# A change to a kernel

A Trainium2 kernel in Tile for eight cores. Each change is traced through the code before it is run; then its result is given, and at the end why.

## The inputs

From the reference program:

~~~python
D_MODEL = 1024
BATCH = 1
SEQ = 1024
DEPTH = 2
N_A_LAYERS = DEPTH // 2
N_B_LAYERS = DEPTH - N_A_LAYERS
HEAD_DIM = 64
MIX_WIDTH = D_MODEL
MEM_HEADS = 4
MEM_WIDTH = MEM_HEADS * HEAD_DIM
N_MEM = 256
LRU_WIDTH = MIX_WIDTH - MEM_WIDTH
LRU_BLOCKS = 6
LRU_BLOCK = LRU_WIDTH // LRU_BLOCKS
CONV_WIDTH = 4
LRU_C = 8.0
SWA_Q_HEADS = (MIX_WIDTH - MEM_WIDTH) // HEAD_DIM
SWA_KV_HEADS = 4
SWA_GROUP = SWA_Q_HEADS // SWA_KV_HEADS
KV_WIDTH = SWA_KV_HEADS * HEAD_DIM
WINDOW = 128
BLOCK = 128
ROPE_DIM = HEAD_DIM // 4
ROPE_THETA = 500000.0
D_FF = -(-8 * D_MODEL // (3 * 256)) * 256
A_IN_WIDTH = 2 * LRU_WIDTH + MEM_WIDTH
B_IN_WIDTH = SWA_Q_HEADS * HEAD_DIM + MEM_WIDTH
EPS = 1e-6
NEG_INF = -1e30
kernel_name = "hybrid_rglru_swa_sink_yoco"
_drawn_inputs = setup_float32
def setup_float32(seed: int = 0) -> dict:
    key = jax.random.key(0)
    ks = jax.random.split(key, 24)
    def nrm(k, shape, scale):
        return jax.random.normal(k, shape, dtype=jnp.float32) * scale
    def gain(k, shape):
        return 1.0 + 0.05 * jax.random.normal(k, shape, dtype=jnp.float32)
    u = jax.random.uniform(ks[14], (N_A_LAYERS, LRU_WIDTH), dtype=jnp.float32,
                           minval=0.81, maxval=0.998)
    a0 = jnp.sqrt(u)
    lru_lambda = jnp.log(a0) - jnp.log1p(-a0)
    return {
        "x": nrm(ks[0], (BATCH, SEQ, D_MODEL), 1.0),
        "mem": nrm(ks[1], (BATCH, N_MEM, D_MODEL), 1.0),
        "norm_mix_pre": gain(ks[2], (DEPTH, D_MODEL)),
        "norm_mix_post": gain(ks[3], (DEPTH, D_MODEL)),
        "norm_ffn_pre": gain(ks[4], (DEPTH, D_MODEL)),
        "norm_ffn_post": gain(ks[5], (DEPTH, D_MODEL)),
        "mem_norm": gain(ks[6], (D_MODEL,)),
        "w_mem_kv": nrm(ks[7], (DEPTH, D_MODEL, 2 * MEM_WIDTH), D_MODEL ** -0.5),
        "w_in_a": nrm(ks[8], (N_A_LAYERS, D_MODEL, A_IN_WIDTH), D_MODEL ** -0.5),
        "conv_w": nrm(ks[9], (N_A_LAYERS, CONV_WIDTH, LRU_WIDTH), CONV_WIDTH ** -0.5),
        "conv_b": nrm(ks[10], (N_A_LAYERS, LRU_WIDTH), 0.02),
        "w_gate_r": nrm(ks[11], (N_A_LAYERS, LRU_BLOCKS, LRU_BLOCK, LRU_BLOCK), LRU_BLOCK ** -0.5),
        "b_gate_r": nrm(ks[12], (N_A_LAYERS, LRU_WIDTH), 0.02),
        "w_gate_i": nrm(ks[13], (N_A_LAYERS, LRU_BLOCKS, LRU_BLOCK, LRU_BLOCK), LRU_BLOCK ** -0.5),
        "b_gate_i": nrm(ks[15], (N_A_LAYERS, LRU_WIDTH), 0.02),
        "lru_lambda": lru_lambda,
        "norm_kv": gain(ks[16], (D_MODEL,)),
        "w_kv_shared": nrm(ks[17], (D_MODEL, 2 * KV_WIDTH), D_MODEL ** -0.5),
        "w_in_b": nrm(ks[18], (N_B_LAYERS, D_MODEL, B_IN_WIDTH), D_MODEL ** -0.5),
        "sinks": nrm(ks[19], (N_B_LAYERS, SWA_Q_HEADS), 1.0),
        "w_out": nrm(ks[20], (DEPTH, MIX_WIDTH, D_MODEL), MIX_WIDTH ** -0.5),
        "w_ffn_in": nrm(ks[21], (DEPTH, D_MODEL, 2 * D_FF), D_MODEL ** -0.5),
        "w_ffn_out": nrm(ks[22], (DEPTH, D_FF, D_MODEL), D_FF ** -0.5),
    }
def setup_float32(seed=0):
    import zlib
    import numpy as np
    out = dict(_drawn_inputs(seed))
    spreads = {}
    factors = {'mem_norm': 2.816, 'b_gate_r': 8.0, 'b_gate_i': 7.689, 'sinks': 18.023, 'norm_kv': 7.444}
    for name, (base, spread) in spreads.items():
        noise = np.random.default_rng([zlib.crc32(name.encode()), seed]).standard_normal(out[name].shape)
        drawn = base * np.exp(spread * noise) if base else spread * noise
        out[name] = __import__('jax').numpy.asarray(drawn.astype(out[name].dtype))
    for name, factor in factors.items():
        out[name] = (out[name] * factor).astype(out[name].dtype)
    return out
def setup_inputs():
    return {k: jnp.asarray(v).astype(jnp.bfloat16) for k, v in setup_float32(0).items()}
~~~

## The kernel

This version passes the check below.

~~~python
from contextlib import ExitStack
import numpy as np
import ml_dtypes
from concourse import bass, mybir
from concourse.libnrt import PhysicalAddress
from concourse.replica_groups import get_dma_mask_from_physical, logical_to_physical_core_id
BF = mybir.dt.bfloat16
F32 = mybir.dt.float32
ALU = mybir.AluOpType
ACTF = mybir.ActivationFunctionType
AX = mybir.AxisListType
POOL = mybir.EngineType.Pool
G8 = [list(range(8))]
EPS = 1e-6
D = 1024
FF = 2816
FH = FF // 2
GROUPS = [(0, 4), (4, 4), (8, 3)]
def input_shard_spec():
    return {}
def _consts():
    bf = ml_dtypes.bfloat16
    ident = np.eye(128, dtype=np.float32).astype(bf)
    per = np.zeros((8, 128, 80), np.float32)
    for r in range(8):
        p, h = r // 2, r % 2
        for b in range(3):
            for s in range(8):
                on = 1.0 if (s % 2 == h and s < 2 * p) else 0.0
                i = b * 8 + s
                if s == 0:
                    per[r, :, i] = 0.0
                    per[r, :, 24 + i] = 0.0
                else:
                    per[r, :, i] = on
                    per[r, :, 24 + i] = 1.0 - on
                per[r, :, 48 + i] = on
        per[r, :, 72] = 0.5 if p == 0 else 0.0
        per[r, :, 73] = 1.0 if p > 0 else 0.0
        per[r, :, 74] = 1.0 - h
        per[r, :, 75] = float(h)
    q = np.arange(128)[:, None]
    c = np.arange(256)[None, :]
    rel = q + 128 - c
    ok = (rel >= 0) & (rel < 128)
    mask = np.zeros((8, 128, 256), np.float32)
    for r in range(8):
        o = ok & ((r > 0) | (c >= 128))
        mask[r] = np.where(o, 0.0, -1e30)
    inv = 1.0 / (500000.0 ** (np.arange(0, 16, 2, dtype=np.float32) / np.float32(16)))
    ang = np.arange(1024, dtype=np.float32)[:, None] * inv[None, :].astype(np.float32)
    cs, sn = np.cos(ang), np.sin(ang)
    rope = np.concatenate([cs, cs, sn, sn], axis=1).astype(np.float32)
    return ident, per, mask.astype(bf), rope
def kernel(tc, ins, outs):
    nc = tc.nc
    ident_np, per_np, mask_np, rope_np = _consts()
    c_ident = nc.inline_tensor(ident_np, name="c_ident")
    c_per = nc.inline_tensor(per_np, name="c_per")
    c_mask = nc.inline_tensor(mask_np, name="c_mask")
    c_rope = nc.inline_tensor(rope_np, name="c_rope")
    pid = nc.sync.partition_id()
    hh = pid % 2
    pp = pid // 2
    es = ExitStack()
    const = es.enter_context(tc.sbuf_pool(name="const", bufs=1))
    wts = es.enter_context(tc.sbuf_pool(name="wts", bufs=1))
    ffw = es.enter_context(tc.sbuf_pool(name="ffw", bufs=1))
    act = es.enter_context(tc.sbuf_pool(name="act", bufs=1))
    rcv = es.enter_context(tc.sbuf_pool(name="rcv", bufs=1))
    psA = es.enter_context(tc.psum_pool(name="psA", bufs=8))
    def bankA(name="bA"):
        return psA.tile([128, 512], F32, name=name, tag="bA")
    def bankAh(name="bAh"):
        return psA.tile([128, 1024], BF, name=name, tag="bA")
    def mm(out, l, r, start, stop, **k):
        return nc.tensor.matmul(out, lhsT=l, rhs=r, start=start, stop=stop, **k)
    SYNC = mybir.DependencyInfo(mybir.DependencyClass.Sync, mybir.DependencyReason.DATA)
    def behind(i, j):
        tc.add_manual_dep(i.ins, j.ins.name, SYNC, reason="pace loads")
    recent = []
    def ld(out, in_, pace=0, after=None):
        i = nc.sync.dma_start(out=out, in_=in_)
        if pace and len(recent) >= pace:
            behind(i, recent[-pace])
        if after is not None:
            behind(i, after)
        recent.append(i)
        return i
    carry_g = rcv.tile([128, 8, 6], F32, name="carry_g")
    rmix = rcv.tile([128, 2, D], BF, name="rmix")
    rhn = [rcv.tile([128, 8, 128], BF, name=f"rhn{l}") for l in range(2)]
    rff = [rcv.tile([128, D], BF, name=f"rff{l}") for l in range(2)]
    rkv = rcv.tile([128, 768], BF, name="rkv")
    rout = rcv.tile([128, 8, D], BF, name="rout")
    rdum = rcv.tile([128, 24], BF, name="rdum")
    mes = ExitStack()
    ma = mes.enter_context(tc.sbuf_pool(name="mixa", bufs=1))
    warm = const.tile([128, 1], F32, name="warm")
    nc.vector.memset(warm[:], 0.0)
    nc.scalar.preload_act_table_set("natural_log_exp_and_others")
    wz = const.tile([128, 512], BF, name="wz")
    nc.vector.memset(wz[:], 0.0)
    x2 = ma.tile([128, 2, D], BF, name="x2", tag="x2")
    xh = act.tile([128, D], BF, name="xh", tag="ho")
    xs = ins["x"][0]
    for t in range(2):
        ld(x2[:, t, :], xs[bass.ds(pp * 256 + t * 128, 128), :])
    ld(xh[0:3, :], xs[bass.ds((pp * 256 + 1021) % 1024, 3), :])
    sc = nc.scalar.dma_start
    ident = const.tile([128, 128], BF, name="ident")
    sc(out=ident[:], in_=c_ident[:, :])
    vA = const.tile([16, 128], BF, name="vA")
    vB = const.tile([56, 128], BF, name="vB")
    vC = const.tile([24, 128], BF, name="vC")
    sc(out=vA[:], in_=ins["norm_mix_pre"].rearrange("l (k p) -> (l k) p", p=128))
    sc(out=vB[0:24, :], in_=ins["conv_w"][0].rearrange("j (b p) -> (j b) p", p=128))
    gq = nc.gpsimd.dma_start
    for i, n in enumerate(["conv_b", "b_gate_r", "b_gate_i", "lru_lambda"]):
        gq(out=vB[24 + 6 * i:30 + 6 * i, :], in_=ins[n][0].rearrange("(b p) -> b p", p=128))
    gq(out=vB[48:56, :], in_=ins["mem_norm"].rearrange("(k p) -> k p", p=128))
    gq(out=vC[0:16, :], in_=ins["norm_ffn_pre"].rearrange("l (k p) -> (l k) p", p=128))
    gq(out=vC[16:24, :], in_=ins["norm_kv"].rearrange("(k p) -> k p", p=128))
    wA = wts.tile([128, 8, 1024], BF, name="wA0", tag="wA")
    wina = ins["w_in_a"][0].rearrange("(k p) c -> p k c", p=128)
    for kh in range(2):
        ld(wA[:, kh * 4:kh * 4 + 4, 0:384], wina[:, kh * 4:kh * 4 + 4, bass.ds(hh * 384, 384)])
    per = const.tile([128, 80], F32, name="per")
    ld(per[:], c_per[bass.ds(pid, 1), :, :].rearrange("o p c -> p (o c)"))
    wg = wts.tile([128, 2, 3, 128], BF, name="wg")
    ld(wg[:, 0], ins["w_gate_r"][0][bass.ds(hh * 3, 3)].rearrange("b i j -> i b j"))
    ld(wg[:, 1], ins["w_gate_i"][0][bass.ds(hh * 3, 3)].rearrange("b i j -> i b j"))
    mem = [act.tile([128, D], BF, name=f"mem{t}", tag="xn", bufs=2) for t in range(2)]
    for t in range(2):
        ld(mem[t][:], ins["mem"][0][t * 128:(t + 1) * 128, :])
    ld(wA[:, :, 384:768], wina[:, :, bass.ds(768 + hh * 384, 384)])
    wmkv = ins["w_mem_kv"]
    wmk0 = wts.tile([128, 8, 2, 128], BF, name="wmk0")
    ld(wmk0[:, :, 0, :], wmkv[0].rearrange("(k p) c -> p k c", p=128)[:, :, bass.ds(hh * 128, 128)])
    ld(wA[:, :, 768:896], wina[:, :, bass.ds(1536 + hh * 128, 128)])
    ld(wmk0[:, :, 1, :], wmkv[0].rearrange("(k p) c -> p k c", p=128)[:, :, bass.ds(256 + hh * 128, 128)])
    wO = wts.tile([128, 8, D], BF, name="wO0", tag="wO")
    ld(wO[:, 0:3, :], ins["w_out"][0][bass.ds(hh * 384, 384), :].rearrange("(k p) c -> p k c", p=128))
    ld(wO[:, 3, :], ins["w_out"][0][bass.ds(768 + hh * 128, 128), :])
    xo = act.tile([128, D], BF, name="xo")
    ld(xo[:], xs[bass.ds(pid * 128, 128), :])
    wM = wts.tile([128, 8, 512], BF, name="wM0", tag="wM")
    ld(wM[:], wmkv[1].rearrange("(k p) c -> p k c", p=128))
    gpost = [None] * 4
    def load_gpost(i, after=None):
        g = const.tile([128, D], BF, name=f"gpost{i}", tag="gpost", bufs=2)
        ld(g[:], ins["norm_mix_post" if i % 2 == 0 else "norm_ffn_post"][i // 2:i // 2 + 1, :].broadcast_to([128, D]),
           pace=2, after=after)
        gpost[i] = g
    def load_win(l, after={}):
        win = ffw.tile([128, 8, 2, FH], BF, name=f"win{l}", tag="win")
        src = ins["w_ffn_in"][l].rearrange("(k p) c -> p k c", p=128)
        i = 0
        for (t0, n) in GROUPS:
            for g in range(2):
                for kh in range(4):
                    ld(win[:, kh * 2:kh * 2 + 2, g, t0 * 128:(t0 + n) * 128],
                       src[:, kh * 2:kh * 2 + 2, bass.ds(g * FF + hh * FH + t0 * 128, n * 128)], pace=3,
                       after=after.get(i))
                    i += 1
        return win
    def load_wout(l, after=None):
        wout = ffw.tile([128, 11, D], BF, name=f"wou{l}", tag="wou")
        srco = ins["w_ffn_out"][l][bass.ds(hh * FH, FH), :].rearrange("(k p) c -> p k c", p=128)
        for a in range(0, 11, 2):
            b = min(a + 2, 11)
            ld(wout[:, a:b, :], srco[:, a:b, :], pace=2, after=after)
        return wout
    identf = const.tile([128, 128], F32, name="identf")
    onesf = const.tile([128, 128], F32, name="onesf")
    nc.gpsimd.memset(onesf[:], 1.0)
    mhalf = const.tile([128, 1], F32, name="mhalf")
    nc.gpsimd.memset(mhalf[:], -0.5)
    nc.gpsimd.tensor_copy(identf[:], ident[:])
    zz = const.tile([128, 256], F32, name="zz")
    nc.gpsimd.memset(zz[:], 0.0)
    diag = const.tile([128, 12, 128], BF, name="diag")
    def columns(v, n, name):
        ps = bankAh()
        nc.tensor.transpose(ps[:, 0:n], v[:], ident[0:n, 0:n])
        o = const.tile([128, n], F32, name=name)
        nc.vector.tensor_copy(o[:], ps[:, 0:n])
        return o
    uid = [0]
    last_junk = [None]
    def sq_sum(src, n=128):
        uid[0] += 1
        ss = act.tile([128, 4], F32, name=f"ss{uid[0]}", tag="ss", bufs=4)
        junk = act.tile([128, D], BF, name=f"jk{uid[0]}", tag="jk", bufs=1)
        o = 0
        for i, s in enumerate(src):
            w = s.shape[-1]
            nc.scalar.activation(junk[0:n, o:o + w], s, ACTF.Square, accum_out=ss[0:n, i:i + 1])
            o += w
        last_junk[0] = junk
        return ss
    def rstd_of(src, n=128):
        ss = sq_sum(src, n)
        r = act.tile([128, 1], F32, name=f"rs{uid[0]}", tag="rs", bufs=8)
        c = ss[0:n, 0:1]
        if len(src) == 3:
            nc.gpsimd.tensor_scalar(c, c, ss[0:n, 1:2], None, op0=ALU.add)
        if len(src) == 1:
            nc.gpsimd.tensor_scalar(c, c, float(D * EPS), None, op0=ALU.add)
        else:
            m = len(src) - 1
            nc.gpsimd.tensor_scalar(c, c, ss[0:n, m:m + 1], float(D * EPS), op0=ALU.add, op1=ALU.add)
        nc.gpsimd.tensor_tensor(r[0:n], ss[0:n, 0:1], mhalf[0:n], op=ALU.pow)
        return r
    def transposed(xn, n=128):
        o = []
        for a, b in ((0, 5), (5, 8)):
            ps = bankAh()
            for k in range(a, b):
                nc.tensor.transpose(ps[:, (k - a) * n:(k - a + 1) * n], xn[0:n, k * 128:(k + 1) * 128], ident[0:n, 0:n])
            o.append(ps[:, 0:(b - a) * n].rearrange("p (k t) -> p k t", k=b - a))
        return o
    def gain_evac(out, ps, g):
        nc.vector.tensor_tensor(out, ps, g.unsqueeze(2).broadcast_to(list(ps.shape)), op=ALU.mult)
    def gain_evac2(out, ps, g, both=False):
        gain_evac(out[:, 0:5, :], ps[0], g[:, 0:5])
        if both:
            gain_evac(out[:, 5:8, :], ps[1], g[:, 5:8])
            return
        for k in range(5, 8):
            nc.scalar.activation(out[:, k, :], ps[1][:, k - 5, :], ACTF.Copy, scale=g[:, k:k + 1])
    def keep_warm(src, n):
        ps = bankA()
        for i in range(n):
            mm(ps[:, 0:src.shape[-1]], wz[:, 0:128], src, True, True)
    HALF = [slice(0, 512), slice(512, 1024)]
    PART = [slice(0, 640), slice(640, 1024)]
    TRI = [slice(0, 512), slice(512, 768), slice(768, 1024)]
    def post(l, halves, base, outs_, parts=HALF):
        r = rstd_of([halves(i) for i in range(len(parts))])
        gm = act.tile([128, D], F32, name=f"gm{l}", tag="pt", bufs=1)
        for i, s in enumerate(parts):
            nc.vector.scalar_tensor_tensor(gm[:, s], halves(i), 32.0, gpost[l][:, s], op0=ALU.mult, op1=ALU.mult)
        def write(o, which=(0, 1)):
            for s in [PART[i] for i in which]:
                nc.vector.scalar_tensor_tensor(o[:, s], gm[:, s], r[:], base[:, s], op0=ALU.mult, op1=ALU.add)
        for o in outs_:
            write(o)
        return write
    def normed2(h):
        r = rstd_of([h[:, s] for s in PART])
        keep_warm(last_junk[0][:, 512:1024], 6)
        uid[0] += 1
        r32 = act.tile([128, 1], F32, name=f"rr{uid[0]}", tag="rs", bufs=8)
        xn = act.tile([128, D], BF, name=f"xn{uid[0]}", tag="xn", bufs=2)
        nc.vector.tensor_scalar(xn[:, 0:640], h[:, 0:640], r[:], 32.0, op0=ALU.mult, op1=ALU.mult)
        nc.gpsimd.tensor_scalar(r32[:], r[:], 32.0, None, op0=ALU.mult)
        nc.scalar.activation(xn[:, 640:1024], h[:, 640:1024], ACTF.Copy, scale=r32[:])
        return xn
    with tc.collective(
        replica_groups=G8,
        shared_outs=[carry_g[:], rmix[:], rhn[0][:], rhn[1][:], rff[0][:], rff[1][:], rkv[:], rout[:], rdum[:]],
        sems=8,
    ) as cc:
        S_CAR, S_MIX, S_HN0, S_HN1, S_FF0, S_FF1, S_KV, S_OUT = cc.sems
        def share_engines(base, target, node, want):
            ph = [logical_to_physical_core_id(base + r, node, trn_type="TRN2") for r in range(8)]
            masks = [get_dma_mask_from_physical(ph[r], ph[target]) for r in range(8)]
            load = [0] * 16
            res = {}
            for r in sorted(range(8), key=lambda r: (bin(masks[r]).count("1"), r)):
                es_ = sorted((e for e in range(16) if masks[r] >> e & 1), key=lambda e: (load[e], e))[:want]
                for e in es_:
                    load[e] += 1
                res[r] = es_
            return res
        def p2p(sem, fn, n=256, eng=16, gather=False):
            for arm in tc.SwitchCoreId([POOL], n=n):
                lg = arm.logical
                rank = lg % 8
                ps = arm.pa.phys
                used = 0
                todo = fn(rank)
                transfers = []
                for (target, src, dst, *want_) in todo:
                    pd = logical_to_physical_core_id(lg - rank + target, arm.node_id_4 & 1, trn_type="TRN2")
                    free = get_dma_mask_from_physical(ps, pd) & ~used
                    want = want_[0] if want_ else eng // len(todo)
                    es_ = [e for e in range(16) if free >> e & 1][:want]
                    if gather:
                        es_ = share_engines(lg - rank, target, arm.node_id_4 & 1, want)[rank]
                    m = sum(1 << e for e in es_)
                    used |= m
                    pa = PhysicalAddress.from_phys(pd)
                    transfers.append(bass.RemoteDMATransfer(
                        dma_engine_mask=m, srcs=[src],
                        dsts=[bass.Dst(dst, rid=pa.rid, pnc=pa.pnc, write_sem=sem.sem)],
                        alu_op=bass.HOSTGEN_ALU_COPY))
                if transfers:
                    cc.remote_dma_fused(transfers)
        def mem_scores(pool, q_of, k_of, nm_):
            ps = [bankA() for b in range(2)]
            for c in range(2):
                for b in range(2):
                    mm(ps[b][:, c * 256:(c + 1) * 256], q_of(b, c), k_of(b, c), True, True)
            return ps
        def mem_soft(pool, ps, nm_, pr):
            nm = pool.tile([128, 4], F32, name=nm_ + "nm")
            for b in range(2):
                nc.vector.tensor_reduce(nm[:, 2 * b:2 * b + 2], ps[b][:].rearrange("p (u m) -> p u m", u=2), axis=AX.X,
                                        op=ALU.max, negate=True)
            sm = pool.tile([128, 4], F32, name=nm_ + "sm")
            for u in range(4):
                nc.scalar.activation(pr[:, u, :], ps[u // 2][:, (u % 2) * 256:(u % 2 + 1) * 256], ACTF.Exp,
                                     bias=nm[:, u:u + 1], accum_out=sm[:, u:u + 1])
            return pr, sm
        def mem_scale(pr, sm):
            nc.vector.reciprocal(sm[:], sm[:])
            for u in range(4):
                nc.vector.tensor_scalar(pr[:, u, :], pr[:, u, :], sm[:, u:u + 1], None, op0=ALU.mult)
        def mem_out(pr, pT, v_of, out_of):
            pt = bankAh()
            for u in range(4):
                for m in range(2):
                    i = u * 2 + m
                    nc.tensor.transpose(pt[:, i * 128:(i + 1) * 128], pr[:, u, m * 128:(m + 1) * 128], ident[:])
            nc.vector.tensor_copy(pT.rearrange("p a b -> p (a b)"), pt[:])
            po = bankA()
            for c in range(2):
                for b in range(2):
                    for m in range(2):
                        mm(po[b * 64:(b + 1) * 64, c * 128:(c + 1) * 128], v_of(b, c, m), pT[:, (b * 2 + c) * 2 + m, :],
                           m == 0, m == 1)
            nc.scalar.copy(out_of, po[:, 0:256])
        def rows_diag(rs, widths, name):
            out = []
            for i, (r, w) in enumerate(zip(rs, widths)):
                dg = ma.tile([128, 128], F32, name=f"{name}d{i}", tag="dg", bufs=3)
                nc.vector.tensor_scalar(dg[0:w, 0:w], identf[0:w, 0:w], r[0:w], 32.0, op0=ALU.mult, op1=ALU.mult)
                out.append(dg)
            return out
        def rows(dgs, widths):
            ps = bankA()
            o = 0
            for dg, w in zip(dgs, widths):
                mm(ps[:, o:o + w], onesf[0:w, :], dg[0:w, 0:w], True, True)
                o += w
            return ps
        man = tc.manual_schedule(engines={mybir.EngineType.PE, mybir.EngineType.DVE, mybir.EngineType.Activation, POOL})
        man.__enter__()
        pack = ffw.tile([128, 11, D], BF, name="pack", tag="wou")[:].rearrange("p a b -> p (a b)")
        hn = pack[:, 0:2080].rearrange("p (k t) -> p k t", k=8)
        xr = ma.tile([128, 3, 260], BF, name="xr")
        xc = ma.tile([128, 3, 256], BF, name="xc")
        memT = pack[:, 2080:4128].rearrange("p (k t) -> p k t", k=8)
        R0 = ma.tile([128, 260], F32, name="R0")
        keep_warm(wz[:], 9)
        rx = [None] * 3
        xt = []
        ssh = act.tile([128, 1], F32, name="ssh")
        jh = act.tile([128, D], F32, name="jh", tag="f")
        rx[0] = act.tile([128, 1], F32, name="rsh")
        nc.vector.scalar_tensor_tensor(jh[0:3, :], xh[0:3, :], 1.0, xh[0:3, :], op0=ALU.mult, op1=ALU.mult, accum_out=ssh[0:3, :])
        for t in range(2):
            rx[1 + t] = rstd_of([x2[:, t, :]])
            xt.append(transposed(x2[:, t, :]))
            if t == 0:
                vecA = columns(vA, 16, "vecA")
                g_mix = [vecA[:, 0:8], vecA[:, 8:16]]
                gain_evac2(hn[:, :, 3:131], xt[0], g_mix[0], both=True)
        nc.gpsimd.tensor_scalar(ssh[0:3, :], ssh[0:3, :], float(D * EPS), None, op0=ALU.add)
        nc.gpsimd.tensor_tensor(rx[0][0:3], ssh[0:3, :], mhalf[0:3], op=ALU.pow)
        hps = bankAh()
        for k in range(8):
            nc.tensor.transpose(hps[:, k * 4:k * 4 + 3], xh[0:3, k * 128:(k + 1) * 128], ident[0:3, 0:3])
        gain_evac2(hn[:, :, 131:259], xt[1], g_mix[0])
        gain_evac(hn[:, :, 0:3], hps[:, 0:32].rearrange("p (k t) -> p k t", k=8)[:, :, 0:3], g_mix[0])
        keep_warm(wz[:], 4)
        vec = columns(vB, 56, "vecB")
        g_mem = vec[:, 48:56]
        v8 = vec[:, 0:48].rearrange("p (g b) -> p g b", g=8)
        sel = const.tile([128, 8, 3], F32, name="sel")
        nc.vector.tensor_scalar(sel[:], v8[:, :, 0:3], per[:, 74:75], None, op0=ALU.mult)
        nc.vector.scalar_tensor_tensor(sel[:], v8[:, :, 3:6], per[:, 75:76], sel[:], op0=ALU.mult, op1=ALU.add)
        cb, b_r, b_i, lam = (sel[:, 4 + i, :] for i in range(4))
        xr_ps = []
        def proj_xr(b):
            ps = bankA()
            for k in range(8):
                mm(ps[:, 0:259], wA[:, k, b * 128:(b + 1) * 128], hn[:, k, 0:259], k == 0, k == 7)
            xr_ps.append(ps)
        def scale_xr(b):
            nc.vector.tensor_tensor(xr[:, b, 0:259], xr_ps[b][:, 0:259], R0[:, 0:259], op=ALU.mult)
        dgx = rows_diag(rx, (3, 128, 128), "R0")
        for b in range(3):
            for j in range(4):
                i = j * 3 + b
                e = nc.gpsimd if (b, j) in ((1, 2), (1, 3), (2, 0), (2, 1), (2, 2), (2, 3)) else nc.vector
                e.tensor_scalar(diag[:, i, :], ident[:], sel[:, j, b:b + 1], None, op0=ALU.mult)
        rm = [None] * 2
        mt = [None] * 2
        proj_xr(0)
        psR = rows(dgx, (3, 128, 128))
        proj_xr(1)
        rm[0] = rstd_of([mem[0][:]])
        l1 = const.tile([128, 3], F32, name="l1")
        nc.scalar.activation(l1[:], lam, ACTF.Abs)
        nc.scalar.activation(l1[:], l1[:], ACTF.Exp, scale=-1.0)
        nc.scalar.activation(l1[:], l1[:], ACTF.Ln, bias=1.0)
        nc.scalar.activation(R0[:, 0:3], psR[:, 0:3], ACTF.Copy, scale=per[:, 73:74])
        nc.scalar.copy(R0[:, 3:259], psR[:, 3:259])
        rm[1] = rstd_of([mem[1][:]])
        nc.gpsimd.memset(rout[:], 0.0)
        nc.scalar.activation(warm[:], warm[:], ACTF.Tanh)
        ls4 = const.tile([128, 3], F32, name="ls4")
        hb = const.tile([128, 6], F32, name="hb")
        nc.vector.tensor_scalar(hb[:].rearrange("p (g b) -> p g b", g=2), sel[:, 5:7, :], 0.5, None, op0=ALU.mult)
        def f32tile(tag, name, **k):
            return act.tile([128, D], F32, name=name, tag=tag, **k)[:, 0:768].rearrange("p (b t) -> p b t", b=3)
        tr = ma.tile([128, 3, 256], BF, name="tr")
        ti = ma.tile([128, 3, 256], BF, name="ti")
        av = f32tile("h", "av", bufs=2)
        uu = f32tile("h", "uu", bufs=2)
        mu = f32tile("pt", "mu")
        hl = f32tile("f", "hl")
        srs = ma.tile([128, 3], F32, name="srs")
        csend = ma.tile([128, 6], F32, name="csend")
        def conv(b):
            ps2 = bankA()
            for j in range(4):
                mm(ps2[:, 0:256], diag[:, j * 3 + b, :], xr[:, b, j:j + 256], j == 0, j == 3)
            nc.vector.tensor_scalar(xc[:, b, :], ps2[:, 0:256], cb[:, b:b + 1], None, op0=ALU.add)
        def gates(b):
            ps = bankA()
            for gi in range(2):
                mm(ps[:, gi * 256:gi * 256 + 256], wg[:, gi, b, :], xc[:, b, :], True, True)
            nc.scalar.activation(tr[:, b, :], ps[:, 0:256], ACTF.Tanh, bias=hb[:, b:b + 1], scale=0.5,
                                 accum_out=srs[:, b:b + 1])
            nc.scalar.activation(av[:, b, :], tr[:, b, :], ACTF.Exp, bias=ls4[:, b:b + 1], scale=ls4[:, b:b + 1])
            nc.scalar.activation(ti[:, b, :], ps[:, 256:512], ACTF.Tanh, bias=hb[:, 3 + b:4 + b], scale=0.5)
        def gate_fin(b):
            m = mu[:, b, :]
            nc.vector.scalar_tensor_tensor(m, av[:, b, :], -1.0, av[:, b, :], op0=ALU.mult, op1=ALU.mult)
            nc.vector.tensor_scalar(m, m, -1.0, 1.0, op0=ALU.max, op1=ALU.add)
            nc.vector.scalar_tensor_tensor(uu[:, b, :], ti[:, b, :], 1.0, xc[:, b, :], op0=ALU.add, op1=ALU.mult)
        nc.vector.tensor_scalar(ls4[:], lam, 0.0, None, op0=ALU.min)
        nc.vector.tensor_tensor(ls4[:], ls4[:], l1[:], op=ALU.subtract)
        nc.vector.tensor_scalar(ls4[:], ls4[:], 4.0, None, op0=ALU.mult)
        gps = []
        gts = []
        gg = ma.tile([128, 3, 256], BF, name="gg")
        yT = ma.tile([128, 4, 256], BF, name="yT")
        def gate_proj(b):
            ps = bankA()
            for k in range(8):
                mm(ps[:, 0:256], wA[:, k, 384 + b * 128:512 + b * 128], hn[:, k, 3:259], k == 0, k == 7)
            gps.append(ps)
        def gate_in(b):
            gt = ma.tile([128, 256], F32, name="gt", tag="gt", bufs=3)
            nc.vector.tensor_tensor(gt[:], gps[b][:, 0:256], R0[:, 3:259], op=ALU.mult)
            gts.append(gt)
        def mem_up(t):
            gain_evac(memT[:, 0:5, t * 128:(t + 1) * 128], mt[t][0], g_mem[:, 0:5])
            gain_evac(memT[:, 5:8, t * 128:(t + 1) * 128], mt[t][1], g_mem[:, 5:8])
        scale_xr(0)
        conv(0)
        scale_xr(1)
        proj_xr(2)
        gates(0)
        conv(1)
        scale_xr(2)
        gate_proj(0)
        gates(1)
        conv(2)
        gate_proj(1)
        gates(2)
        gate_proj(2)
        mt[0] = transposed(mem[0][:])
        psq = bankA()
        for k in range(8):
            mm(psq[:, 0:256], wA[:, k, 768:896], hn[:, k, 3:259], k == 0, k == 7)
        mt[1] = transposed(mem[1][:])
        keep_warm(wz[:], 7)
        gate_fin(0)
        gate_fin(1)
        dgm = rows_diag(rm, (128, 128), "Rm")
        sg = ma.tile([128, 3], F32, name="sg")
        nc.vector.scalar_tensor_tensor(sg[:], srs[:], 256.0, ls4[:], op0=ALU.add, op1=ALU.mult)
        nc.scalar.activation(csend[:, 0:3], sg[:], ACTF.Exp)
        gate_fin(2)
        for b in range(3):
            nc.scalar.activation(mu[:, b, :], mu[:, b, :], ACTF.Sqrt, scale=0.25)
        for b in range(3):
            gate_in(b)
        def mult_u(b, e):
            nc.vector.tensor_tensor(mu[:, b, 0:1], mu[:, b, 0:1], per[:, 72:73], op=ALU.max)
            e.tensor_tensor(uu[:, b, :], uu[:, b, :], mu[:, b, :], op=ALU.mult)
        def scan0(b):
            nc.vector.tensor_tensor_scan(hl[:, b, :], av[:, b, :], uu[:, b, :], 0.0, op0=ALU.mult, op1=ALU.add)
        mult_u(0, nc.vector)
        mult_u(1, nc.gpsimd)
        scan0(0)
        mult_u(2, nc.vector)
        scan0(1)
        scan0(2)
        cl = nc.vector.tensor_copy(csend[:, 3:6].unsqueeze(2), hl[:, :, 255:256])
        inc = cc.remote_dma_broadcast_einops(carry_g[:], csend[:], remote_sem=S_CAR, repeat="R p f -> S p R f")
        for b in range(3):
            nc.scalar.activation(gg[:, b, :], gts[b][:], ACTF.Gelu_apprx_tanh)
        nc.scalar.preload_act_table_set("exp_and_others")
        mem_up(0)
        mem_up(1)
        psRm = rows(dgm, (128, 128))
        Rm = act.tile([128, 260], F32, name="Rm")
        nc.vector.tensor_copy(Rm[:, 0:256], psRm[:, 0:256])
        mkT0 = ma.tile([128, 256], F32, name="mkT0")
        mv0 = ma.tile([128, 2, 128], BF, name="mv0")
        mqT = ma.tile([128, 256], F32, name="mqT")
        nc.vector.scalar_tensor_tensor(mqT[:], psq[:, 0:256], 0.125, R0[:, 3:259], op0=ALU.mult, op1=ALU.mult)
        psk = bankA()
        for k in range(8):
            mm(psk[:, 0:256], wmk0[:, k, 0, :], memT[:, k, :], k == 0, k == 7)
        nc.vector.tensor_tensor(mkT0[:], psk[:, 0:256], Rm[:, 0:256], op=ALU.mult)
        psc = mem_scores(ma, lambda b, c: mqT[b * 64:(b + 1) * 64, c * 128:(c + 1) * 128],
                         lambda b, c: mkT0[b * 64:(b + 1) * 64, :], "m0")
        psv0 = bankA()
        for t in range(2):
            for k in range(8):
                mm(psv0[:, t * 128:t * 128 + 128], memT[:, k, t * 128:(t + 1) * 128], wmk0[:, k, 1, :],
                   k == 0, k == 7)
        keep_warm(wz[:], 6)
        pr, sm = mem_soft(ma, psc, "m0", pack[:, 4128:5152].rearrange("p (u m) -> p u m", u=4))
        for t in range(2):
            nc.vector.tensor_scalar(mv0[:, t, :], psv0[:, t * 128:t * 128 + 128], rm[t][:], 32.0,
                                    op0=ALU.mult, op1=ALU.mult)
        cc.wait_inc(S_CAR, inc, acquire=[carry_g[:]])
        ca = ma.tile([128, 3, 8], F32, name="ca")
        cbt = ma.tile([128, 3, 8], F32, name="cbt")
        v3 = lambda o: per[:, o:o + 24].rearrange("p (b s) -> p b s", b=3)
        nc.vector.tensor_tensor(ca[:], carry_g[:, :, 0:3].rearrange("p s b -> p b s"), v3(0), op=ALU.mult)
        nc.vector.tensor_tensor(cbt[:], carry_g[:, :, 3:6].rearrange("p s b -> p b s"), v3(48), op=ALU.mult)
        nc.vector.tensor_tensor(ca[:], ca[:], v3(24), op=ALU.add)
        cs = ma.tile([128, 3, 8], F32, name="cs")
        nc.vector.tensor_tensor_scan(cs[:].rearrange("p b s -> p (b s)"), ca[:].rearrange("p b s -> p (b s)"),
                                     cbt[:].rearrange("p b s -> p (b s)"), 0.0, op0=ALU.mult, op1=ALU.add)
        def scan1(b, e):
            nc.vector.tensor_tensor_scan(hl[:, b, :], av[:, b, :], uu[:, b, :], cs[:, b, 7:8], op0=ALU.mult, op1=ALU.add)
            e.tensor_tensor(yT[:, b, :], hl[:, b, :], gg[:, b, :], op=ALU.mult)
        scan1(0, nc.gpsimd)
        nc.vector.reciprocal(sm[:], sm[:])
        for u in range(4):
            nc.scalar.activation(pr[:, u, :], pr[:, u, :], ACTF.Copy, scale=sm[:, u:u + 1])
        scan1(1, nc.gpsimd)
        scan1(2, nc.vector)
        keep_warm(wz[:], 3)
        mem_out(pr, pack[:, 5152:6176].rearrange("p (u m) -> p u m", u=8), lambda b, c, m: mv0[:, m, b * 64:(b + 1) * 64], yT[:, 3, :])
        part = ma.tile([128, 2, D], BF, name="part", tag="x2")
        cps = []
        psw = [[bankA() for n in range(2)] for t in range(2)]
        for t in range(2):
            for n in range(2):
                for k in range(4):
                    mm(psw[t][n][:], yT[:, k, t * 128:(t + 1) * 128], wO[:, k, n * 512:(n + 1) * 512], k == 0, k == 3)
                cps.append((nc.vector.tensor_copy if n == 0 else nc.scalar.copy)(part[:, t, HALF[n]], psw[t][n][:]))
        p2p(S_MIX, lambda r: [(r - r % 2 + t, part[:, t, :], rmix[:, r % 2, :]) for t in range(2)], n=128)
        load_gpost(0, after=cl)
        win0 = load_win(0, after={12: cps[-2]})
        mkT1 = act.tile([128, 2, 256], BF, name="mkT1")
        mv1 = act.tile([128, 2, 256], BF, name="mv1")
        psk = bankA()
        for j in range(2):
            for k in range(8):
                mm(psk[:, j * 256:(j + 1) * 256], wM[:, k, j * 128:(j + 1) * 128], memT[:, k, :], k == 0, k == 7)
        psv = bankA()
        for t in range(2):
            for k in range(8):
                mm(psv[:, t * 256:(t + 1) * 256], memT[:, k, t * 128:(t + 1) * 128], wM[:, k, 256:512],
                   k == 0, k == 7)
        vec = columns(vC, 24, "vecC")
        g_ffn = [vec[:, 0:8], vec[:, 8:16]]
        g_kv = vec[:, 16:24]
        r32m = act.tile([128, 2], F32, name="r32m")
        for t in range(2):
            nc.gpsimd.tensor_scalar(r32m[:, t:t + 1], rm[t][:], 32.0, None, op0=ALU.mult)
        Rm_, psk_, psv_ = Rm, psk, psv
        def mem1_up():
            nc.vector.tensor_tensor(mkT1[:], psk_[:].rearrange("p (j t) -> p j t", j=2),
                                    Rm_[:, 0:256].unsqueeze(1).broadcast_to([128, 2, 256]), op=ALU.mult)
            for t in range(2):
                nc.scalar.activation(mv1[:, t, :], psv_[:, t * 256:(t + 1) * 256], ACTF.Copy, scale=r32m[:, t:t + 1])
        cc.wait_inc(S_MIX, 16, acquire=[rmix[:]])
        mes.close()
        keep_warm(wz[:], 14)
        mixed = act.tile([128, D], F32, name="mixed", tag="f")
        for s in PART:
            nc.vector.tensor_tensor(mixed[:, s], rmix[:, 0, s], rmix[:, 1, s], op=ALU.add)
        h1 = act.tile([128, D], F32, name="h1", tag="h", bufs=2)
        post(0, lambda i: mixed[:, PART[i]], xo, [h1], parts=PART)
        def ffn(l, h_in, win, S_HN, S_FF, fp, later):
            xn = normed2(h_in)
            hT = fp.tile([128, 8, 128], BF, name=f"hT{l}")
            gain_evac2(hT, transposed(xn), g_ffn[l])
            p2p(S_HN, lambda r: [(r ^ 1, hT[:], rhn[l][:])], n=128)
            if l == 0:
                mem1_up()
            mids = []
            wout = None
            for who, src in enumerate((hT, rhn[l])):
                if who == 1:
                    cc.wait_inc(S_HN, 16, acquire=[rhn[l][:]])
                mid = fp.tile([128, 11, 128], BF, name=f"mid{l}{who}")
                for (t0, n) in GROUPS:
                    pg = bankA()
                    pu = bankA()
                    for i in range(n):
                        f = (t0 + i) * 128
                        for g, ps in enumerate((pg, pu)):
                            for k in range(8):
                                m_ = mm(ps[:, i * 128:(i + 1) * 128], win[:, k, g, f:f + 128], src[:, k, :],
                                        k == 0, k == 7)
                                if wout is None:
                                    wout = later(m_)
                    sl = fp.tile([128, 512], BF, name="sl", tag="sl", bufs=2)
                    nc.scalar.activation(sl[:, 0:n * 128], pg[:, 0:n * 128], ACTF.Silu)
                    nc.vector.tensor_tensor(mid[:, t0:t0 + n, :].rearrange("p a b -> p (a b)"), sl[:, 0:n * 128],
                                            pu[:, 0:n * 128], op=ALU.mult)
                mids.append(mid)
            if l == 0:
                nc.scalar.preload_act_table(ACTF.Exp)
            fpart = fp.tile([128, D], BF, name=f"fp{l}")
            def outp(mid, evac):
                for c in TRI:
                    w = c.stop - c.start
                    ps = bankA()
                    for k in range(11):
                        mm(ps[:, 0:w], mid[:, k, :], wout[:, k, c], k == 0, k == 10)
                    evac(c, ps[:, 0:w])
            outp(mids[1], lambda c, ps: nc.scalar.copy(fpart[:, c], ps))
            p2p(S_FF, lambda r: [(r ^ 1, fpart[:], rff[l][:])], n=128)
            cc.wait_inc(S_FF, 16, acquire=[rff[l][:]])
            f = act.tile([128, D], F32, name=f"f{l}", tag="f")
            outp(mids[0], lambda c, ps: nc.vector.tensor_tensor(f[:, c], ps, rff[l][:, c], op=ALU.add))
            if l == 0:
                keep_warm(wz[:], 8)
            return f
        L1 = {}
        def later0(m_):
            w = load_wout(0, after=m_)
            load_gpost(1)
            wkv = wts.tile([128, 8, 512], BF, name="wkv", tag="wM")
            ld(wkv[:], ins["w_kv_shared"].rearrange("(k p) c -> p k c", p=128), pace=2)
            wB = wts.tile([128, 8, 1024], BF, name="wB", tag="wA")
            for i in range(4):
                ld(wB[:, 2 * i:2 * i + 2], ins["w_in_b"][0].rearrange("(k p) c -> p k c", p=128)[:, 2 * i:2 * i + 2], pace=2)
            wO1 = wts.tile([128, 8, D], BF, name="wO1", tag="wO")
            for i in range(4):
                ld(wO1[:, 2 * i:2 * i + 2, :],
                   ins["w_out"][1][256 * i:256 * i + 256, :].rearrange("(g d) c -> d g c", d=128), pace=2)
            rope = const.tile([128, 32], F32, name="rope")
            ld(rope[:], c_rope[bass.ds(pid * 128, 128), :], pace=2)
            msk = const.tile([128, 256], BF, name="msk")
            ld(msk[:], c_mask[bass.ds(pid, 1), :, :].rearrange("o p c -> p (o c)"), pace=2)
            snk = const.tile([128, 12], BF, name="snk")
            ld(snk[:], ins["sinks"][0:1, :].broadcast_to([128, 12]), pace=2)
            L1.update(wkv=wkv, wB=wB, wO1=wO1, rope=rope, msk=msk, snk=snk)
            return w
        with tc.sbuf_pool(name="ff0", bufs=1, reuse_waits="tile") as fp:
            f0 = ffn(0, h1, win0, S_HN0, S_FF0, fp, later0)
            load_gpost(2)
            win1 = load_win(1)
        wkv, wB, wO1, rope, msk, snk = (L1[k] for k in ("wkv", "wB", "wO1", "rope", "msk", "snk"))
        h2 = act.tile([128, D], F32, name="h2", tag="h", bufs=2)
        h2b = act.tile([128, D], BF, name="h2b", tag="xn", bufs=2)
        write_h = post(1, lambda i: f0[:, TRI[i]], h1, [h2b], parts=TRI)
        with tc.sbuf_pool(name="mixb", bufs=1, reuse_waits="tile") as mb:
            snf = mb.tile([128, 12], F32, name="snf")
            nsk = mb.tile([128, 12], F32, name="nsk")
            nc.gpsimd.tensor_copy(snf[:], snk[:])
            nc.gpsimd.tensor_scalar(nsk[:], snf[:], -1.0, None, op0=ALU.mult)
            r2 = rstd_of([h2b[:, s] for s in PART])
            xt = transposed(h2b[:])
            hk = mb.tile([128, 8, 128], BF, name="hk")
            hq = mb.tile([128, 8, 128], BF, name="hq")
            gain_evac2(hk, xt, g_kv)
            gain_evac2(hq, xt, g_mix[1])
            rk = mb.tile([128, 2], F32, name="rk")
            rops = mb.tile([128, 2, 32], F32, name="rops")
            for i, f in enumerate((32.0, 4.0)):
                nc.gpsimd.tensor_scalar(rk[:, i:i + 1], r2[:], f, None, op0=ALU.mult)
                nc.gpsimd.tensor_scalar(rops[:, i, :], rope[:], r2[:], f, op0=ALU.mult, op1=ALU.mult)
            def do_rope(ps, H, i, dst):
                A = mb.tile([128, 8, 16], F32, name="rA", tag="rA", bufs=2)
                B = mb.tile([128, 8, 16], F32, name="rB", tag="rB", bufs=2)
                A, B = A[:, 0:H], B[:, 0:H]
                nc.vector.tensor_tensor(A, ps[:, :, 0:16], rops[:, i, 0:16].unsqueeze(1).broadcast_to([128, H, 16]), op=ALU.mult)
                nc.vector.tensor_tensor(B, ps[:, :, 0:16], rops[:, i, 16:32].unsqueeze(1).broadcast_to([128, H, 16]), op=ALU.mult)
                nc.vector.tensor_tensor(dst[:, :, 0:8], A[..., 0:8], B[..., 8:16], op=ALU.subtract)
                nc.vector.tensor_tensor(dst[:, :, 8:16], A[..., 8:16], B[..., 0:8], op=ALU.add)
            heads = lambda ap: ap.rearrange("p (h d) -> p h d", d=64)
            def proj(src, w, c0, n):
                ps = bankA()
                for k in range(8):
                    mm(ps[:, 0:n], src[:, k, :], w[:, k, c0:c0 + n], k == 0, k == 7)
                return ps
            kvx = mb.tile([128, 768], BF, name="kvx")
            ksb = mb.tile([128, 256], BF, name="ksb")
            qsb = mb.tile([128, 1024], BF, name="qsb")
            qT = mb.tile([128, 8, 128], BF, name="qT")
            oT = mb.tile([128, 8, 128], BF, name="oT")
            def q_up(j0, j1, eng):
                ps = bankAh()
                for j in range(j0, j1):
                    nc.tensor.transpose(ps[:, (j - j0) * 128:(j - j0 + 1) * 128], qsb[:, j * 128:(j + 1) * 128], ident[:])
                eng(qT[:, j0:j1, :].rearrange("p a b -> p (a b)"), ps[:, 0:(j1 - j0) * 128])
            def q_in(ps, c0):
                nc.vector.tensor_scalar(qsb[:, c0:c0 + 256], ps[:, 0:256], rk[:, 1:2], None, op0=ALU.mult)
                do_rope(heads(ps[:, 0:256]), 4, 1, heads(qsb[:, c0:c0 + 256]))
            psk = proj(hk, wkv, 0, 256)
            write_h(h2, (0,))
            nc.vector.tensor_scalar(ksb[:], psk[:, 0:256], rk[:, 0:1], None, op0=ALU.mult)
            do_rope(heads(psk[:, 0:256]), 4, 0, heads(ksb[:]))
            psv = proj(hk, wkv, 256, 256)
            nc.scalar.activation(kvx[:, 512:768], psv[:, 0:256], ACTF.Copy, scale=rk[:, 0:1])
            write_h(h2, (1,))
            psq0 = proj(hq, wB, 0, 256)
            kt = bankAh()
            for n in range(4):
                for d in range(2):
                    nc.tensor.transpose(kt[d * 64:(d + 1) * 64, n * 128:(n + 1) * 128], ksb[:, n * 64:(n + 1) * 64], ident[:])
            nc.vector.tensor_copy(kvx[:, 0:512], kt[:, 0:512])
            p2p(S_KV, lambda r: [((r + 1) % 8, kvx[:], rkv[:])], n=256, eng=8)
            q_in(psq0, 0)
            psq1 = proj(hq, wB, 256, 256)
            q_in(psq1, 256)
            psm_ = proj(hq, wB, 768, 256)
            nc.scalar.activation(qsb[:, 768:1024], psm_[:, 0:256], ACTF.Copy, scale=rk[:, 1:2])
            psq2 = proj(hq, wB, 512, 256)
            q_up(6, 8, nc.scalar.copy)
            psc = mem_scores(mb, lambda b, c: qT[b * 64:(b + 1) * 64, 6 + c, :],
                             lambda b, c: mkT1[b * 64:(b + 1) * 64, c, :], "m1")
            q_up(0, 4, nc.vector.tensor_copy)
            prb = ffw.tile([128, 11, D], BF, name="pack1", tag="wou")[:].rearrange("p a b -> p (a b)")[:, 0:4096].rearrange(
                "p (h m) -> p h m", h=16)
            nmx = mb.tile([128, 16], F32, name="nmx")
            sme = mb.tile([128, 16], F32, name="sme")
            es_ = mb.tile([128, 16], F32, name="es")
            rsm = mb.tile([128, 16], F32, name="rsm")
            osb = mb.tile([128, 1024], BF, name="osb")
            sps = {3: psc}
            def scores_own(i):
                ps = [bankA() for b in range(2)]
                sps[i] = ps
                for b in range(2):
                    mm(ps[b][:], ident[:], msk[:].unsqueeze(1).broadcast_to([128, 2, 256]), True, False, skip_group_check=True)
                scores_half(i, kvx, 128, False)
            def scores_half(i, kk, off, last):
                for c in range(2):
                    for b in range(2):
                        h = 4 * i + 2 * c + b
                        kv = h // 3
                        o = c * 256 + off
                        mm(sps[i][b][:, o:o + 128], qT[b * 64:(b + 1) * 64, h // 2, :],
                           kk[b * 64:(b + 1) * 64, kv * 128:(kv + 1) * 128], False, last and c == 1, skip_group_check=True)
            def soft_max(i):
                for b in range(2):
                    cs_ = slice(4 * i + b, 4 * i + b + 3, 2)
                    nc.vector.tensor_reduce(nmx[:, cs_], sps[i][b][:].rearrange("p (h m) -> p h m", h=2), axis=AX.X,
                                            op=ALU.max, negate=True)
                if i < 3:
                    cs_ = slice(4 * i, 4 * i + 4)
                    nc.vector.tensor_tensor(nmx[:, cs_], nmx[:, cs_], nsk[:, cs_], op=ALU.min)
                    nc.gpsimd.tensor_tensor(es_[:, cs_], snf[:, cs_], nmx[:, cs_], op=ALU.add)
            def soft_exp(i):
                for b in range(2):
                    for c in range(2):
                        h = 4 * i + 2 * c + b
                        nc.scalar.activation(prb[:, h, :], sps[i][b][:, c * 256:(c + 1) * 256], ACTF.Exp,
                                             bias=nmx[:, h:h + 1], accum_out=sme[:, h:h + 1])
                if i < 3:
                    nc.scalar.activation(es_[:, 4 * i:4 * i + 4], es_[:, 4 * i:4 * i + 4], ACTF.Exp)
            def pv(i, eng):
                pt = bankAh()
                for u in range(4):
                    for m in range(2):
                        j = u * 2 + m
                        nc.tensor.transpose(pt[:, j * 128:(j + 1) * 128], prb[:, 4 * i + u, m * 128:(m + 1) * 128], ident[:])
                pT = mb.tile([128, 8, 128], BF, name="pT", tag="pT", bufs=2)
                eng(pT[:].rearrange("p a b -> p (a b)"), pt[:])
                cs_ = slice(4 * i, 4 * i + 4)
                if i < 3:
                    nc.gpsimd.tensor_tensor(sme[:, cs_], sme[:, cs_], es_[:, cs_], op=ALU.add)
                nc.vector.reciprocal(rsm[:, cs_], sme[:, cs_])
                po = bankA()
                for u in range(4):
                    kv = (4 * i + u) // 3
                    for m in range(2):
                        if i == 3:
                            v = mv1[:, m, u * 64:(u + 1) * 64]
                        else:
                            v = (rkv, kvx)[m][:, 512 + kv * 64:512 + (kv + 1) * 64]
                        mm(po[:, u * 64:(u + 1) * 64], pT[:, u * 2 + m, :], v, m == 0, m == 1)
                nc.vector.tensor_tensor(heads(osb[:, i * 256:(i + 1) * 256]), heads(po[:, 0:256]),
                                        rsm[:, cs_].unsqueeze(2).broadcast_to([128, 4, 64]), op=ALU.mult)
            def o_up(i, eng):
                ps = bankAh()
                for j in range(2):
                    nc.tensor.transpose(ps[:, j * 128:(j + 1) * 128], osb[:, (2 * i + j) * 128:(2 * i + j + 1) * 128], ident[:])
                eng(oT[:, 2 * i:2 * i + 2, :].rearrange("p a b -> p (a b)"), ps[:, 0:256])
            soft_max(3)
            scores_own(0)
            soft_exp(3)
            q_in(psq2, 512)
            cc.wait_inc(S_KV, 8, acquire=[rkv[:]])
            scores_half(0, rkv, 0, True)
            soft_max(0)
            soft_exp(0)
            q_up(4, 6, nc.vector.tensor_copy)
            scores_own(1)
            scores_half(1, rkv, 0, True)
            soft_max(1)
            soft_exp(1)
            pv(3, nc.vector.tensor_copy)
            scores_own(2)
            scores_half(2, rkv, 0, True)
            keep_warm(wz[:], 3)
            soft_max(2)
            soft_exp(2)
            pv(0, nc.vector.tensor_copy)
            o_up(3, nc.vector.tensor_copy)
            keep_warm(wz[:], 3)
            pv(1, nc.vector.tensor_copy)
            o_up(0, nc.vector.tensor_copy)
            keep_warm(wz[:], 3)
            pv(2, nc.vector.tensor_copy)
            o_up(1, nc.scalar.copy)
            psm = [bankA() for n in range(2)]
            def w_out(j, n, first, last):
                mm(psm[n][:], oT[:, j, :], wO1[:, j, n * 512:(n + 1) * 512], first, last)
            for j in (6, 7, 0, 1, 2, 3):
                for n in range(2):
                    w_out(j, n, j == 6, False)
            o_up(2, nc.vector.tensor_copy)
            for n in range(2):
                for j in (4, 5):
                    w_out(j, n, False, j == 5)
            keep_warm(wz[:], 8)
            h3 = act.tile([128, D], F32, name="h3", tag="h", bufs=2)
            post(2, lambda i: psm[i][:], h2, [h3])
        def later1(m_):
            w = load_wout(1, after=m_)
            load_gpost(3)
            return w
        with tc.sbuf_pool(name="ff1", bufs=1, reuse_waits="tile") as fp:
            for step in range(2):
                p2p(S_OUT, lambda r: [(r, wz[:, 0:8], rdum[:, 8 * step:8 * step + 8], 16)] if r else [], n=256)
            f1 = ffn(1, h3, win1, S_HN1, S_FF1, fp, later1)
        ho = act.tile([128, D], BF, name="ho", tag="ho")
        post(3, lambda i: f1[:, TRI[i]], h3, [ho], parts=TRI)
        man.__exit__(None, None, None)
        p2p(S_OUT, lambda r: [(0, ho[:], rout[:, r, :], 4)], n=256, gather=True)
        cc.wait_inc(S_OUT, 32, acquire=[rout[:]])
    for i in range(4):
        (nc.sync if i % 2 == 0 else nc.scalar).dma_start(
            out=outs[0][0, i * 256:(i + 1) * 256, :].rearrange("(r p) f -> p r f", p=128), in_=rout[:, 2 * i:2 * i + 2, :])
    es.close()
~~~

## The check

Each version is built for the chip and then run in the instruction-level simulator with its race detector on. The run must end, and the outputs must be finite and agree with the reference within bounds. A version can fail by a data race, a semaphore race, a deadlock, NaN or inf, wrong values, a read of memory that it has not written, or a refusal by the build. The simulator fills memory that was never written with NaN and refuses most reads of bytes that still belong to an earlier tile. Tile gives a tile its slot at its first write; tiles of one tag take their slots in the order in which the code first writes them, while other ready work may be reordered; a deadlock over slots is found when the kernel is built.

## Change 1, to the kernel above

~~~diff
--- before.py
+++ after.py
@@ -93,7 +93,7 @@
     rff = [rcv.tile([128, D], BF, name=f"rff{l}") for l in range(2)]
     rkv = rcv.tile([128, 768], BF, name="rkv")
     rout = rcv.tile([128, 8, D], BF, name="rout")
-    rdum = rcv.tile([128, 24], BF, name="rdum")
+    rdum = rcv.tile([128, 8], BF, name="rdum")
     mes = ExitStack()
     ma = mes.enter_context(tc.sbuf_pool(name="mixa", bufs=1))
     warm = const.tile([128, 1], F32, name="warm")
@@ -269,7 +269,9 @@
             load = [0] * 16
             res = {}
             for r in sorted(range(8), key=lambda r: (bin(masks[r]).count("1"), r)):
-                es_ = sorted((e for e in range(16) if masks[r] >> e & 1), key=lambda e: (load[e], e))[:want]
+                al = [e for e in range(16) if masks[r] >> e & 1]
+                st = len(al) // want
+                es_ = [al[(r + i * st) % len(al)] for i in range(want)]
                 for e in es_:
                     load[e] += 1
                 res[r] = es_
@@ -851,14 +853,14 @@
             load_gpost(3)
             return w
         with tc.sbuf_pool(name="ff1", bufs=1, reuse_waits="tile") as fp:
-            for step in range(2):
-                p2p(S_OUT, lambda r: [(r, wz[:, 0:8], rdum[:, 8 * step:8 * step + 8], 16)] if r else [], n=256)
+            for step in range(1):
+                p2p(S_OUT, lambda r: [(r, wz[:, 0:8], rdum[:], 16)] if r else [], n=256)
             f1 = ffn(1, h3, win1, S_HN1, S_FF1, fp, later1)
         ho = act.tile([128, D], BF, name="ho", tag="ho")
         post(3, lambda i: f1[:, TRI[i]], h3, [ho], parts=TRI)
         man.__exit__(None, None, None)
-        p2p(S_OUT, lambda r: [(0, ho[:], rout[:, r, :], 4)], n=256, gather=True)
-        cc.wait_inc(S_OUT, 32, acquire=[rout[:]])
+        p2p(S_OUT, lambda r: [(0, ho[:], rout[:, r, :], 2)], n=256, gather=True)
+        cc.wait_inc(S_OUT, 16, acquire=[rout[:]])
     for i in range(4):
         (nc.sync if i % 2 == 0 else nc.scalar).dma_start(
             out=outs[0][0, i * 256:(i + 1) * 256, :].rearrange("(r p) f -> p r f", p=128), in_=rout[:, 2 * i:2 * i + 2, :])
~~~

### Trace

1. The diff by hunk.
   - `rdum` shrinks from `[128, 24]` to `[128, 8]` BF in pool `rcv`. It is listed in `shared_outs`.
   - `share_engines` replaces the load-sorted choice by `al`, `st = len(al) // want` and `es_ = [al[(r + i * st) % len(al)] for i in range(want)]`.
   - The dummy loop goes from `range(2)` to `range(1)`, and its destination from `rdum[:, 8 * step:8 * step + 8]` to `rdum[:]`. The semaphore is `S_OUT`.
   - The final gather asks for 2 engines instead of 4 per sender, and the wait on `S_OUT` goes from 32 to 16. No PSUM bank and no pool tag is touched.

2. `rdum`: its only uses are the tile call, `shared_outs` and the dummy transfer. The source is `wz[:, 0:8]`, `[128, 8]` BF, and the destination is now `rdum[:]`, `[128, 8]` BF. The shapes agree. `wz` is filled by `nc.vector.memset(wz[:], 0.0)` at the start. No column at 8 or above is named any more, so nothing goes out of bounds. Nothing reads `rdum`. In the earlier code columns 16 to 23 were never used, and columns 8 to 15 only by the second trip, now removed, so the shrink takes no live bytes.

3. What one transfer adds to a semaphore. The unchanged waits calibrate it. `S_HN` sends one transfer per rank with `eng=16`, so want is 16, and waits for 16. `S_KV` has `eng=8`, one transfer, and waits for 8. `S_MIX` has two entries, so want is `16 // 2 = 8`; each rank receives from two senders (ranks 2p and 2p+1 both target ranks 2p and 2p+1), and 8 + 8 = 16 matches its wait. Each selected engine therefore adds one on the target. This agrees with the Trainium skill's page on DMA, where each participating engine's last descriptor posts a +1 after that engine's data.

4. `share_engines` by hand. Question: can the new index repeat an engine, so that `sum(1 << e for e in es_)` carries into a wrong bit? A repeat needs `st % len(al) == 0` for want 2, which means `st == 0`, or `len(al)` below 2. The old version took a slice of at most `want = 4` entries and the old wait of 32 on rank 0 needed all of 8 × 4, so every `al` has at least 4 entries. With 4 entries `st` is 2, with 8 it is 4, with 16 it is 8. In each case the indices r and r + st differ modulo the length.
   - Rank 0, length 16: indices 0 and 8.
   - Rank 3, length 16: 3 and 11.
   - Rank 7, length 16: 7 and 15; at length 4: 7 % 4 = 3 and 9 % 4 = 1.
   Two distinct bits every time, all taken from the permitted mask. The mask `m` has exactly two bits.

5. Does the lost load balancing create a conflict? `load` is still incremented but no longer read, which is harmless. If masks are shorter than 16, two senders can pick the same engine number. The former choice placed 8 × 4 = 32 uses on 16 numbers, so numbers were already shared. The Trainium skill's DMA page says an engine round-robins between the queues it has work for; sharing costs time, not data. Destinations `rout[:, r, :]` are disjoint for r = 0 to 7, so order among senders is irrelevant to the bytes.

6. Semaphore total on rank 0. For rank 0 the dummy lambda returns `[]`, so `transfers` stays empty and no increment goes to it from there. The gather sends from ranks 0 to 7, each to target 0 with 2 engines: 8 × 2 = 16. The wait is 16, the full total. No subset of increments can satisfy it early, so all of `rout` has landed when it passes.

7. Semaphore total on ranks 1 to 7. The gather targets only rank 0, so their only increments come from the dummy: target r itself, `want_` 16. The mask from a core to itself gave 16 engines in the old version, since two dummies had to make 32. One dummy now gives 16, and the wait is 16. No hang: the count is reached exactly. Could a leftover increment remain or arrive later? One trip only, `step` = 0, so none. The old pair of dummies, which both fed one wait, is now a single transfer, and nothing else feeds it.

8. Does the removed trip carry an order that others relied on? The dummy has no `cc.wait_inc` of its own, and what it delivered was `rdum[:, 8:16]` and 16 increments on the rank's own semaphore. The Pool instructions around it are the `S_KV` work of `mixb` before and the `S_HN` send of `ffn(1, ...)` after. `p2p(S_HN, ...)` takes its data from `hT`, whose order comes from tile tracking. Nothing depends on the second trip.

9. Memory around `rout`. `nc.gpsimd.memset(rout[:], 0.0)` writes every byte on every rank early, so ranks 1 to 7 read zeros, never unwritten bytes. Could a remote write overtake rank 0's memset? On Pool the memset precedes `mult_u(1, nc.gpsimd)`, whose product `scan0(1)` on DVE reads before `csend` is filled and sent by `cc.remote_dma_broadcast_einops(carry_g...)`, and every rank needs all carries before its later stages through `cc.wait_inc(S_CAR, inc, ...)`. The gather comes from far beyond that wait. This chain is not altered by the diff; fewer engines only lengthen the transfer.

10. Size per engine. `ho` is `[128, 1024]` BF, 2048 bytes per partition. Two engines carry 64 rows each, or 65 descriptors with the completion, where it was 32 plus one. The DMA page's 65,535 limit is for the SP and Activation queues; 65 is far below it. `remote_dma_fused` is not printed, and whether it bounds anything tied to this count is not shown; the same total of 128 rows is sent as before. Is `ho` stable during the longer send? Its tag `ho` was last used by `xh`, and no later tile takes it.

11. Weighing. No step produced a fault. The riskiest new point is the `S_OUT` count of 16 on two different kinds of rank; it closes by 8 × 2 on rank 0 and 1 × 16 on each other rank, against `cc.wait_inc(S_OUT, 16, acquire=[rout[:]])`, with distinct engines by step 4. The residual doubt is unseen limits inside the fused remote transfer. The forecast is a pass.

Verdict before the run: it passes the check (chance of passing: 93 in 100).

### Result

The version passed the check.

## Why change 1 passed

A near version failed with a data race:

~~~text
concourse.bass_interp.WorkerRaceCondition: Worker process crashed during simulation: 2 (exit code 1), 3 (exit code 1), 4 (exit code 1), 5 (exit code 1), 7 (exit code 1), 8 (exit code 1)
Worker 2 raised bass_rust.RaceCondition: Multi-core race on rdum_122: prior op issued by core 1, current op issued by core 1 (detected on core 1)
WRITE(rdum_122) without proper synchronization with prior op WRITE(rdum_122) that updates collective_7_88 to 16, but this WRITE only waited on collective_7_88 >= 0.
[cut]
~~~

From that version to this one:

~~~diff
--- before.py
+++ after.py
@@ -854,5 +854,5 @@
             return w
         with tc.sbuf_pool(name="ff1", bufs=1, reuse_waits="tile") as fp:
-            for step in range(4):
+            for step in range(1):
                 p2p(S_OUT, lambda r: [(r, wz[:, 0:8], rdum[:], 16)] if r else [], n=256)
             f1 = ffn(1, h3, win1, S_HN1, S_FF1, fp, later1)
@@ -860,6 +860,6 @@
         post(3, lambda i: f1[:, TRI[i]], h3, [ho], parts=TRI)
         man.__exit__(None, None, None)
-        p2p(S_OUT, lambda r: [(0, ho[:], rout[:, r, :], 8)], n=256, gather=True)
-        cc.wait_inc(S_OUT, 64, acquire=[rout[:]])
+        p2p(S_OUT, lambda r: [(0, ho[:], rout[:, r, :], 2)], n=256, gather=True)
+        cc.wait_inc(S_OUT, 16, acquire=[rout[:]])
     for i in range(4):
         (nc.sync if i % 2 == 0 else nc.scalar).dma_start(
~~~

The riskiest place is the dummy send, which now writes all of `rdum[:]`. The passing kernel wrote `rdum[:, 8 * step:8 * step + 8]`, so its two sends touched columns 0 to 7 and 8 to 15, disjoint bytes. This version drops that separation, and `for step in range(1)` is what keeps it right: each of ranks 1 to 7 issues one write, with no second to order.

The near version pairs the same destination with `for step in range(4)`. Its message names WRITE(rdum_122) against a prior WRITE(rdum_122) that takes collective_7_88 to 16, while the later one waited only for >= 0. Both are issued by core 1, so the pair is two successive trips. Nothing between them waits for `S_OUT`; the only `cc.wait_inc(S_OUT, ...)` follows the loop and does not order these two writes. The deciding rule comes from the message, and the DMA page of the Trainium skill agrees: two DMAs on one engine or queue are not ordered without a completion wait.

The near version's counts were consistent, 4 × 16 = 64 and, if every mask holds at least 8 engines, 8 × 8 = 64. Here they are 1 × 16 and 8 × 2, both matching 16, with two distinct engines per sender.

On a chip. No chip run of this version is shown, and a pass in the simulator leaves that open.

The trace in hindsight. The forecast was right. Steps 6 and 7 decided the counts: 16 on rank 0 and 16 on ranks 1 to 7, both correct on recount. Step 7 notes "One trip only" but uses it for leftover increments; no step asks whether two dummy writes could meet in `rdum[:]`, the fault the near run shows.

Step 8 is false in "The Pool instructions around it are the `S_KV` work of `mixb` before and the `S_HN` send": the nearest are the `nc.gpsimd` operations of `rstd_of`, from `post(2, ...)` before and `normed2` after. Its conclusion stands.

Step 10 guesses an even row split and leaves `remote_dma_fused` unprinted; the pass settles that doubt for the simulator. Step 9's order of memset before arrival rests partly on unprinted collective code.

To carry over. When a repeated remote send loses its per-trip destination slice, count the trips: with more than one, look for a completion wait between successive writes of the same bytes, besides recounting the semaphore total.
